# A change to a kernel

A Trainium2 kernel in Tile for eight cores. Each change is traced through the code before it is run; then its result is given, and at the end why.

## The inputs

From the reference program:

~~~python
D_MODEL = 1024
BATCH = 1
SEQ = 512
DEPTH = 2
N_META = 16
HG_HEADS = 8
HG_KDIM = 128
HG_VDIM = 128
HG_WIDTH = HG_HEADS * HG_VDIM
HG_QK_WIDTH = HG_HEADS * HG_KDIM
CHUNK = 16
AT_HEADS = 8
AT_HEAD_DIM = 64
AT_WIDTH = AT_HEADS * 2 * AT_HEAD_DIM
MIX_WIDTH = HG_WIDTH + AT_WIDTH
Q_BLOCK = 128
ROPE_THETA = 10000.0
NORM_EPS = 1e-6
F_FLOOR = 1e-30
IN_COLS = (HG_QK_WIDTH, HG_QK_WIDTH, HG_QK_WIDTH, HG_WIDTH, HG_WIDTH,
           AT_WIDTH, AT_WIDTH, AT_WIDTH, AT_WIDTH)
IN_WIDTH = 9216
kernel_name = "hymba_hgrn2_diffattn_encoder"
_drawn_inputs = setup_float32
def setup_float32(seed: int = 0) -> dict:
    key = jax.random.key(0)
    ks = jax.random.split(key, 10)
    f32 = jnp.float32
    return {
        "x": jax.random.normal(ks[0], (BATCH, SEQ, D_MODEL), f32),
        "meta_tokens": jax.random.normal(ks[1], (N_META, D_MODEL), f32),
        "norm_g": 1.0 + 0.02 * jax.random.normal(ks[2], (DEPTH, D_MODEL), f32),
        "w_in": jax.random.normal(ks[3], (DEPTH, D_MODEL, IN_WIDTH), f32) * D_MODEL ** -0.5,
        "hg_lb_logits": jax.random.normal(ks[4], (DEPTH, 2, HG_QK_WIDTH), f32),
        "hg_norm_g": 1.0 + 0.02 * jax.random.normal(ks[5], (DEPTH, HG_VDIM), f32),
        "diff_lambda": 0.1 * jax.random.normal(ks[6], (DEPTH, 4, AT_HEAD_DIM), f32),
        "diff_subln_g": 1.0 + 0.02 * jax.random.normal(ks[7], (DEPTH, 2 * AT_HEAD_DIM), f32),
        "w_out": jax.random.normal(ks[8], (DEPTH, MIX_WIDTH, D_MODEL), f32) * MIX_WIDTH ** -0.5,
        "final_norm_g": 1.0 + 0.02 * jax.random.normal(ks[9], (D_MODEL,), f32),
    }
def setup_float32(seed=0):
    import zlib
    import numpy as np
    out = dict(_drawn_inputs(seed))
    spreads = {}
    factors = {'hg_norm_g': 4.737, 'diff_subln_g': 6.23, 'final_norm_g': 2.855}
    for name, (base, spread) in spreads.items():
        noise = np.random.default_rng([zlib.crc32(name.encode()), seed]).standard_normal(out[name].shape)
        drawn = base * np.exp(spread * noise) if base else spread * noise
        out[name] = jnp.asarray(drawn.astype(out[name].dtype))
    for name, factor in factors.items():
        out[name] = (out[name] * factor).astype(out[name].dtype)
    return out
def setup_inputs():
    return {k: jnp.asarray(v).astype(jnp.bfloat16) for k, v in setup_float32(0).items()}
~~~

## The kernel

This version passes the check below. Parts that the changes do not touch are left out, as marked.

~~~python
import math
import numpy as np
import ml_dtypes
from concourse import mybir
import concourse.bass as bass
from concourse.kernels.custom_comms import mesh
BF = mybir.dt.bfloat16
F32 = mybir.dt.float32
U8 = mybir.dt.uint8
I32 = mybir.dt.int32
ALU = mybir.AluOpType
ACTF = mybir.ActivationFunctionType
AX = mybir.AxisListType
GRP = [list(range(8))]
T = 528
NX = 512
PADT = 544
EPS = 1e-6
SLOTS = (1, 2, 0, 5, 6, 3, 7, 4, 8)
QT = [(j * 128, 128) for j in range(4)] + [(512, 16)]
LV = (1, 2, 4, 8, 16)
def input_shard_spec():
    return {}
def _tables():
    pos = np.concatenate([np.arange(16, 528), np.arange(16)]).astype(np.float32)
    inv = (10000.0 ** (-np.arange(0, 64, 2, dtype=np.float32) / 64)).astype(np.float32)
    ang = pos[None, :] * inv[:, None]
    c = np.tile(np.cos(ang), (4, 1)).astype(np.float32)
    s = np.tile(np.sin(ang), (4, 1)).astype(np.float32)
# ... lines 30 to 35 left out
    ident = np.eye(128, dtype=np.float32)
    m4 = (np.arange(128)[:, None] % 32 == np.arange(128)[None, :] % 32).astype(np.float32)
    mats = np.stack([ident, rot, m4], axis=1).astype(ml_dtypes.bfloat16)
    masks = np.zeros((128, 6, 2, 160), np.uint8)
    s_ = np.arange(128)[:, None] % 32
    t_ = np.arange(160)[None, :] % 32
    for i, n in enumerate(LV):
        same = (s_ // (2 * n)) == (t_ // (2 * n))
        f = same & ((s_ // n) % 2 == 0) & ((t_ // n) % 2 == 1)
# ... lines 45 to 47 left out
    masks[:, 5, 0] = s_ == t_
    return cs, mats, masks
def kernel(tc, ins, outs):
    nc = tc.nc
# ... lines 52 to 56 left out
    from contextlib import ExitStack
    with ExitStack() as es:
        P = es.enter_context(tc.sbuf_pool(name="per", bufs=1))
        W2 = es.enter_context(tc.sbuf_pool(name="wk", bufs=2))
        PO = es.enter_context(tc.psum_pool(name="po", bufs=1))
        pp = {}
        PB = es.enter_context(tc.psum_pool(name="pb", bufs=3))
        def psum_phase(kind, tag):
            if pp:
                pp["es"].close()
            pe = pp["es"] = ExitStack()
            if kind == "w":
                pp["b"] = pe.enter_context(tc.psum_pool(name=f"pd{tag}", bufs=2))
                pp["ring"] = [PB]
            else:
                if kind == "o":
                    pp["o"] = pe.enter_context(tc.psum_pool(name=f"po{tag}", bufs=3))
                n = 4 if kind == "s" else 1
                pa = pe.enter_context(tc.psum_pool(name=f"ps{tag}", bufs=n))
                pp["ring"] = [PB] * 3 + [pa] * n
            pp["i"] = 0
        es.callback(lambda: pp["es"].close())
        psum_phase("s", "i")
        def big():
            return pp["b"].tile([128, 1024], F32, name="big")
        def sm(shape=(128, 512), dt=F32):
            pool = pp["ring"][pp["i"] % len(pp["ring"])]
            pp["i"] += 1
            return pool.tile(list(shape), dt, name="sm")
        def lasting_only():
            pp["ring"] = [PB]
        def acc():
            return pp["o"].tile([128, 512], F32, name="ob")
        def acc1():
            return PO.tile([128, 512], F32, name="o")
        dma = nc.sync.dma_start
        dma2 = nc.scalar.dma_start
        def log_tables():
            nc.scalar.preload_act_table_set("natural_log_exp_and_others")
        def tanh_tables():
            nc.scalar.preload_act_table_set("exp_and_others")
        es.enter_context(tc.manual_schedule(engines={mybir.EngineType.PE, mybir.EngineType.Activation}))
        log_tables()
        xn = P.tile([128, 4, 1024], BF, name="xn")
        xm = P.tile([16, 1024], BF, name="xm")
        mats = P.tile([128, 3, 128], BF, name="mats")
        vecs = P.tile([20, 128], BF, name="vecs")
        lbv = P.tile([4, 128], BF, name="lbv")
# ... lines 105 to 111 left out
        W = [[None] * 6 for _ in range(2)]
        masks = P.tile([128, 6, 2, 160], U8, name="masks")
        cst = P.tile([128, 2, T], F32, name="cst")
        def load_w(l):
            src = ins["w_in"][l].rearrange("(k p) c -> p k c", p=128)
            for g in range(5):
                w = P.tile([128, 8, 128], BF, name=f"w{l}_{g}")
# ... lines 119 to 127 left out
            w = P.tile([128, 8, 4, 128], BF, name=f"w{l}_n")
# ... lines 129 to 132 left out
        lamv = P.tile([128, 2, 4, 64], BF, name="lamv")
        dma(out=lamv[:].rearrange("p a b c -> p (a b c)"),
            in_=ins["diff_lambda"][:, :, :].rearrange("a b c -> (a b c)").unsqueeze(0).to_broadcast([128, 512]))
        xom = P.tile([16, 128], BF, name="xom")
        dma(out=xom[:], in_=ins["meta_tokens"][:, bass.ds(pid * 128, 128)])
        res0 = P.tile([128, 2, 256], BF, name="res0")
        for c in range(2):
            for g in range(4):
                dma(out=res0[32 * g:32 * g + 32, c, :], in_=ins["x"][0][bass.ds(pid * 32 + 256 * c, 32), 256 * g:256 * g + 256])
        wo = [None, None]
        def load_wo(l, gate=None):
            wo[l] = P.tile([128, 16, 1024], BF, name=f"wo{l}")
            src = ins["w_out"][l].rearrange("(k p) c -> p k c", p=128)
            for q in range(4):
                if gate is not None:
                    nc.gpsimd.tensor_copy(wo[l][0:1, 4 * q, 0:1], gate)
                dma(out=wo[l][:, 4 * q:4 * q + 4, :], in_=src[:, 4 * q:4 * q + 4, :])
        wo0c = P.tile([128, 16, 128], BF, name="wo0c")
# ... lines 151 to 154 left out
        for nm_, v in (("g1t", ins["norm_g"][1]), ("fgt", ins["final_norm_g"])):
            t = P.tile([128, 256], BF, name=nm_)
# ... lines 157 to 161 left out
        halft = P.tile([128, 1], F32, name="half")
        nc.vector.memset(halft[:], 0.5)
        epst = P.tile([128, 1], F32, name="epst")
        nc.vector.memset(epst[:], EPS)
        def rsqrt(ss, nrow, ncol, denom, tag):
            y = P.tile([128, ncol], F32, name=f"ry{tag}")
            y = y[0:nrow, :]
            nc.scalar.activation(y, ss, ACTF.Ln, scale=1.0 / denom, bias=epst[0:nrow, :])
            nc.scalar.activation(y, y, ACTF.Exp, scale=-0.5)
            return y
        def newton_rsqrt(ss, nrow, ncol, denom, tag):
            v = P.tile([128, ncol], F32, name=f"nv{tag}")
            y = P.tile([128, ncol], F32, name=f"ny{tag}")
            a = P.tile([128, ncol], F32, name=f"na{tag}")
            it = P.tile([128, ncol], I32, name=f"ni{tag}")
            v, y, a, it = v[0:nrow, :], y[0:nrow, :], a[0:nrow, :], it[0:nrow, :]
            nc.vector.tensor_scalar(v, ss, 1.0 / denom, EPS, op0=ALU.mult, op1=ALU.add)
            nc.vector.tensor_scalar(it, v.bitcast(I32), 1, None, op0=ALU.logical_shift_right)
            nc.vector.tensor_scalar(y.bitcast(I32), it, -1, 0x5F3759DF, op0=ALU.mult, op1=ALU.add)
            for _ in range(2):
                nc.vector.scalar_tensor_tensor(a, y, -0.5, y, op0=ALU.mult, op1=ALU.mult)
                nc.vector.tensor_tensor(a, a, v, op=ALU.mult)
                nc.vector.scalar_tensor_tensor(y, a, 1.5, y, op0=ALU.add, op1=ALU.mult)
            return y
        zz = P.tile([128, 512], BF, name="zz")
        nc.gpsimd.memset(zz[:], 0.0)
        def warm(n, cols=512):
            ps = sm()
            for _ in range(n):
                nc.tensor.matmul(ps[:, 0:cols], zz[:, 0:128], zz[:, 0:cols], start=True, stop=True)
        warm(13)
        uxs = [None, None]
        def new_ux(c):
            return P.tile([128, 8, 256], BF, name=f"ux{c}")
        def new_um():
            return P.tile([128, 8, 16], BF, name="um")
        vt = P.tile([128, 20], F32, name="vt")
        vt_ps = sm((128, 1024), BF)
        nc.tensor.transpose(vt_ps[:, 0:20], vecs[:], ident[0:20, 0:20])
        nc.vector.tensor_copy(vt[:], vt_ps[:, 0:20])
        ssx = P.tile([128, 4], F32, name="ssx")
        Dx = P.tile([128, 4, 128], BF, name="Dx")
        rxs = [None, None]
        def xsq(j):
            jk = W2.tile([128, 1024], BF, name="jkx")
            if j != 1:
                nc.scalar.activation(jk[:], xn[:, j, :], ACTF.Square, accum_out=ssx[:, j:j + 1])
            else:
                nc.vector.scalar_tensor_tensor(jk[:], xn[:, j, :], 1.0, xn[:, j, :], op0=ALU.mult, op1=ALU.mult, accum_out=ssx[:, j:j + 1])
        def xrs(c):
            rx = rsqrt(ssx[:, 2 * c:2 * c + 2], 128, 2, 1024.0, f"x{c}")
            for j in (2 * c, 2 * c + 1):
                nc.vector.tensor_scalar(Dx[:, j, :], ident, rx[:, j % 2:j % 2 + 1], None, op0=ALU.mult)
        def xtr(c):
            uxs[c] = new_ux(c)
            for j in (2 * c, 2 * c + 1):
                sl = slice(128 * (j % 2), 128 * (j % 2) + 128)
                for h in range(2):
                    ps = sm()
                    for k in range(4):
                        nc.tensor.matmul(ps[:, 128 * k:128 * k + 128], xn[:, j, (4 * h + k) * 128:(4 * h + k) * 128 + 128], Dx[:, j, :], start=True, stop=True)
                    nv = 4 if h == 0 else 2
                    nc.vector.tensor_tensor(uxs[c][:, 4 * h:4 * h + nv, sl], ps[:, 0:128 * nv].rearrange("p (k t) -> p k t", k=nv),
# ... lines 225 to 237 left out
        jk = W2.tile([128, 1024], BF, name="jkx")
        ssm0 = P.tile([16, 1], F32, name="ssm0")
        nc.vector.scalar_tensor_tensor(jk[0:16, :], xm[:], 1.0, xm[:], op0=ALU.mult, op1=ALU.mult, accum_out=ssm0[:])
        rxm = newton_rsqrt(ssm0[:], 16, 1, 1024.0, "xm")
        Dm = P.tile([16, 16], BF, name="Dm")
        nc.vector.tensor_scalar(Dm[:], ident[0:16, 0:16], rxm, None, op0=ALU.mult)
        def meta_u(src, D, l):
            um_ = new_um()
            mps = sm()
            for k in range(8):
                nc.tensor.matmul(mps[:, 16 * k:16 * k + 16], src[:, k * 128:k * 128 + 128], D[:], start=True, stop=True)
            nc.vector.tensor_tensor(um_[:], mps[:, 0:128].rearrange("p (k t) -> p k t", k=8),
                                    vt[:, 8 * l:8 * l + 8].unsqueeze(2).to_broadcast([128, 8, 16]), op=ALU.mult)
            return um_
        lbd = P.tile([128, 2], F32, name="lbd")
        av = P.tile([128, 3, 2], F32, name="av")
        lam_init = [0.8 - 0.6 * math.exp(-0.3 * l) for l in range(2)]
        gains = P.tile([128, 2, 2], F32, name="gains")
# ... lines 256 to 258 left out
        nlam = P.tile([128, 2], F32, name="nlam")
        ldot = P.tile([128, 4], F32, name="ldot")
        lprod = P.tile([128, 64], F32, name="lprod")
        lexp = P.tile([128, 2, 2], F32, name="lexp")
        m4f = P.tile([128, 128], F32, name="m4f")
        identf = P.tile([128, 128], F32, name="identf")
        h1 = P.tile([128, 2, 256], F32, name="h1")
        def late_setup():
            lb_ps = sm((128, 1024), BF)
            nc.tensor.transpose(lb_ps[:, 0:4], lbv[:], ident[0:4, 0:4])
            lbt = P.tile([128, 4], F32, name="lbt")
# ... lines 270 to 285 left out
        XP = P.tile([128, 2, PADT], BF, name="XP")
        XS = P.tile([128, 2, PADT], BF, name="XS")
        q0 = P.tile([128, PADT], BF, name="q0")
# ... lines 289 to 291 left out
        KF, QG = XS[:, 0, :], XS[:, 1, :]
        QF, KG = XP[:, 0, :], XP[:, 1, :]
        qks = {g: P.tile([128, PADT], BF, name=f"qr{g}") for g in (3, 4)}
        nc.gpsimd.memset(qks[3][:, T:PADT], 0.0)
        sos = [P.tile([128, 2, 5], F32, name=f"so{l}") for l in range(2)]
        for so_ in sos:
            nc.gpsimd.memset(so_[:], 1.0)
        SEG = ((0, 256), (256, T))
        SC = ((0, 1), (2, 3, 4))
        def cstart(c, g):
            return 128 * c + 32 * g if c < 4 else 512
        def layer(l, uxs, um):
            nq = 5 if l == 0 else 4
            def projT(g, s):
                ps = sm()
                for k in range(8):
                    nc.tensor.matmul(ps[:, 0:256], W[l][g][:, k, :], uxs[s][:, k, :], start=(k == 0), stop=(k == 7))
                if s == 1:
                    for k in range(8):
                        nc.tensor.matmul(ps[:, 256:272], W[l][g][:, k, :], um[0][:, k, :], start=(k == 0), stop=(k == 7))
                return ps
            Tt = P.tile([128, 2, T], F32, name="T1_")
            kdst = (XS[:, 0, :], XP[:, 1, :])
            def hg_gate(d, s):
# ... lines 316 to 318 left out
                th = W2.tile([128, 272], F32, name="th")
# ... lines 320 to 327 left out
            def hg_q(s):
                a0, a1 = SEG[s]
                ps = projT(2, s)
                nc.scalar.copy(q0[:, a0:a1], ps[:, 0:a1 - a0])
                nc.vector.tensor_tensor(XP[:, 0, a0:a1], q0[:, a0:a1], Tt[:, 0, a0:a1], op=ALU.mult)
                nc.gpsimd.tensor_tensor(XS[:, 1, a0:a1], q0[:, a0:a1], Tt[:, 1, a0:a1], op=ALU.mult)
            hs = {}
            def update(s, n, Tc):
                a0 = SEG[s][0]
                L = (SEG[s][1] if n <= 8 else a0 + 256) - a0
                nb = L // n
                xb = XP[:, :, a0:a0 + L].rearrange("p a (b h n) -> p a b h n", h=2, n=n)[:, :, :, 1, :]
                xa = XS[:, :, a0:a0 + L].rearrange("p a (b h n) -> p a b h n", h=2, n=n)[:, :, :, 0, :]
                tv = Tc[:, :, 0:nb].rearrange("p a (b h) -> p a b h", h=2)
                shp = [128, 2, nb // 2, n]
                if n < 128:
                    nc.vector.tensor_tensor(xb, xb, tv[:, :, :, 0].unsqueeze(3).to_broadcast(shp), op=ALU.mult)
                    nc.gpsimd.tensor_tensor(xa, xa, tv[:, :, :, 1].unsqueeze(3).to_broadcast(shp), op=ALU.mult)
                else:
                    for d in range(2):
                        nc.vector.tensor_scalar(xb[:, d, 0, :], xb[:, d, 0, :], tv[:, d, 0, 0:1], None, op0=ALU.mult)
                        nc.vector.tensor_scalar(xa[:, d, 0, :], xa[:, d, 0, :], tv[:, d, 0, 1:2], None, op0=ALU.mult)
                Tn = P.tile([128, 2, nb // 2], F32, name=f"T{2 * n}_{s}")
                nc.vector.tensor_tensor(Tn[:], tv[:, :, :, 0], tv[:, :, :, 1], op=ALU.mult)
                return Tn
            def hg_levels(s):
# ... lines 354 to 356 left out
                Sc = P.tile([128, 2, w], BF, name=f"Sc{s}")
# ... lines 358 to 366 left out
                Tc = Tt[:, :, SEG[s][0]:SEG[s][1]]
                for i, n in enumerate(LV):
                    pc = sm()
                    for d, (k_, q_) in enumerate(((KF, QF), (KG, QG))):
                        for ci, c in enumerate(cs_):
                            for g in range(4):
                                b = cstart(c, g)
                                o = w * d + 32 * ci
                                nc.tensor.matmul(pc[32 * g:32 * g + 32, o:o + 32], k_[:, b:b + 32], q_[:, b:b + 32],
                                                 start=True, stop=True, tile_position=(0, 32 * g))
                    Tn = update(s, n, Tc)
                    nc.vector.copy_predicated(Sc[:], masks[:, i, :, 0:w], pc[:, 0:2 * w].rearrange("p (a b) -> p a b", a=2))
                    Tc = Tn
                    yield
                o0 = 256 * s
                hs["Sd", s] = P.tile([128, 256], BF, name=f"Sds{s}")
                Sds = hs["Sd", s][:].rearrange("p (j t) -> p j t", j=2)
                for n in (32, 64):
                    Sd = sm()
                    for j in js:
                        for b in range(64 // n):
# ... lines 388 to 390 left out
                            nc.tensor.matmul(Sd[a0:a0 + n, cb - o0:cb - o0 + n], KF[:, ca:ca + n], QF[:, cb:cb + n],
                                             start=True, stop=True, tile_position=(0, a0))
                            nc.tensor.matmul(Sd[b0:b0 + n, ca - o0:ca - o0 + n], KG[:, cb:cb + n], QG[:, ca:ca + n],
                                             start=True, stop=True, tile_position=(0, b0))
                    if n == 32:
                        for ji in range(2):
                            for d in range(2):
                                for g in range(4):
                                    o = Sd[32 * g:32 * g + 32, 128 * ji + 32 * g:128 * ji + 32 * g + 32]
                                    nc.tensor.matmul(o, ident[:, 32 * g:32 * g + 32], Sc[:, d, 32 * ji:32 * ji + 32],
                                                     start=(d == 0), stop=(d == 1), tile_position=(0, 32 * g))
                    Tc = update(s, n, Tc)
                    Sdr = Sd[:, 0:256].rearrange("p (j t) -> p j t", j=2)
                    for h in range(2):
# ... lines 405 to 407 left out
                if l == 0 and s == 1:
                    hs["mm"] = P.tile([16, 16], BF, name="Smm")
                    nc.gpsimd.tensor_tensor(hs["mm"][:], Sc[0:16, 0, 64:80], Sc[0:16, 1, 64:80], op=ALU.add)
                S1p = sm()
                for i in js:
                    j = i ^ 1
                    k_, q_ = (KF, QF) if i < j else (KG, QG)
                    nc.tensor.matmul(S1p[:, 128 * i - o0:128 * i - o0 + 128], k_[:, 128 * i:128 * i + 128], q_[:, 128 * j:128 * j + 128], start=True, stop=True)
                hs["T", s] = update(s, 128, Tc)
                hs["S1", s] = P.tile([128, 256], BF, name=f"S1s{s}")
                nc.scalar.copy(hs["S1", s][:], S1p[:, 0:256])
                yield
            def hg_cross():
                hs["S2"] = P.tile([128, 1024], BF, name="S2s")
                for hf in range(2):
                    S2p = sm()
                    for i in (2 * hf, 2 * hf + 1):
                        j0 = 2 if hf == 0 else 0
                        k_, q_ = (KF, QF) if hf == 0 else (KG, QG)
                        nc.tensor.matmul(S2p[:, 256 * (i % 2):256 * (i % 2) + 256], k_[:, 128 * i:128 * i + 128], q_[:, 128 * j0:128 * j0 + 256], start=True, stop=True)
                    (nc.scalar.copy if hf else nc.vector.tensor_copy)(hs["S2"][:, 512 * hf:512 * hf + 512], S2p[:])
                for d in range(2 if l == 0 else 1):
                    nc.vector.tensor_scalar(XP[:, d, 256:512], XP[:, d, 256:512], hs["T", 0][:, d, 0:1], None, op0=ALU.mult)
                yield
                Smf_p = sm()
                nc.tensor.matmul(Smf_p[0:16, :], KF[:, 512:528], QF[:, 0:512], start=True, stop=True)
                hs["mf"] = P.tile([16, 512], BF, name="Smf")
                nc.scalar.copy(hs["mf"][:], Smf_p[0:16, :])
                if l == 0:
                    Smb_p = sm()
                    for i in range(4):
                        nc.tensor.matmul(Smb_p[:, 16 * i:16 * i + 16], KG[:, 128 * i:128 * i + 128], QG[:, 512:528], start=True, stop=True)
                    hs["mb"] = P.tile([128, 64], BF, name="Smb")
                    nc.scalar.copy(hs["mb"][:], Smb_p[:, 0:64])
                yield
            qk = {g: qks[g] for g in (3, 4)}
            def rope_proj(g, s):
# ... lines 445 to 447 left out
                qc = W2.tile([128, 272], BF, name="qc")
                qs = W2.tile([128, 272], BF, name="qs")
                if g == 3 and s == 0:
                    qf = W2.tile([128, 272], F32, name="qf")
# ... lines 452 to 456 left out
                eng.tensor_tensor(qs[:, 0:n], src[:, 0:n], cst[:, 1, a0:a1], op=ALU.mult)
                return g, s, qc, qs
            def rope_mix(g, s, qc, qs):
                a0, a1 = SEG[s]
                n = a1 - a0
                pr = sm()
                nc.tensor.matmul(pr[:, 0:n], ident, qc[:, 0:n], start=True, stop=False)
                nc.tensor.matmul(pr[:, 0:n], rot, qs[:, 0:n], start=False, stop=True)
                nc.scalar.activation(qk[g][:, a0:a1], pr[:, 0:n], ACTF.Copy, scale=0.125 if g == 3 else 1.0)
            V = P.tile([128, 5, 2, 128], BF, name="V")
            G = P.tile([128, 5, 2, 128], BF, name="G")
            wn = W[l][5]
            def nat(j, part):
                ps = sm()
                for k in range(8):
                    nc.tensor.matmul(ps[:, 0:256], uxs[j // 2][:, k, 128 * (j % 2):128 * (j % 2) + 128], wn[:, k, 2 * part:2 * part + 2, :].rearrange("p a b -> p (a b)"),
                                     start=(k == 0), stop=(k == 7))
                src = ps[:, 0:256]
                if part == 0:
                    nc.scalar.copy(V[:, j, :, :].rearrange("p a b -> p (a b)"), src)
                else:
                    sg = W2.tile([128, 256], F32, name="sg")
                    nc.scalar.activation(sg[:], src, ACTF.Tanh, scale=0.5)
                    nc.vector.scalar_tensor_tensor(G[:, j, :, :].rearrange("p a b -> p (a b)"), sg[:], 1.0, src, op0=ALU.add, op1=ALU.mult)
            def nat_meta():
                ps = sm()
                gs = range(4) if l == 0 else range(2)
                for k in range(8):
# ... lines 485 to 488 left out
                if l == 0:
                    for g in range(2):
                        src = ps[64 + 32 * g:80 + 32 * g, 0:128]
                        sg = W2.tile([128, 256], F32, name="sg")
                        nc.scalar.activation(sg[0:16, 0:128], src, ACTF.Tanh, scale=0.5)
                        nc.vector.scalar_tensor_tensor(G[0:16, 4, g, :], sg[0:16, 0:128], 1.0, src, op0=ALU.add, op1=ALU.mult)
            rp = {}
            lev = [None, None]
            def op_g0(s): hg_gate(0, s)
            def op_g1(s): hg_gate(1, s)
            def op_q(s):
                hg_q(s)
                lev[s] = hg_levels(s)
            def op_r3(s): rp[3, s] = rope_proj(3, s)
            def op_r4(s): rp[4, s] = rope_proj(4, s)
            def op_m3(s): rope_mix(*rp[3, s])
            def op_m4(s): rope_mix(*rp[4, s])
            def op_s(s): next(lev[s])
            def op_V(j): nat(j, 0)
            def op_G(j): nat(j, 1)
            def op_um(_): um.append(meta_u(xm, Dm, 0) if l == 0 else meta_u(umn[0], ident[0:16, 0:16], 1))
            def op_nm(_): nat_meta()
            def op_late(_): late_setup()
            hgx = hg_cross()
            def op_x(_): next(hgx)
            ops = dict(g0=op_g0, g1=op_g1, q=op_q, r3=op_r3, r4=op_r4, m3=op_m3, m4=op_m4, s=op_s, V=op_V, G=op_G, um=op_um, nm=op_nm,
                       late=op_late, x=op_x)
            if l == 0:
                plan = """g0:0 g1:0 q:0 r3:0 s:0 um:1 g0:1 s:0 g1:1 s:0 q:1 s:0 r4:0 s:1 s:0 r3:1 s:1 s:0 V:0 m3:0 r4:1 s:1 s:0 V:1 m4:0 s:1 s:0 G:0 m3:1 G:1 s:1
                    m4:1 late:0 s:1 G:2 b:0 s:1 nm:0 s:1 G:3"""
                plan2 = """S:4 e0:4 x:0 V:2 S:0 x:0 e0:0 e1:0 V:3 Tr:4 ev:4 S:1 ho:0 e0:1 e1:1 PV:4 Tr:0 ev:0 hq:0 S:2 PV:0 e0:2 e1:2 log:0
                    Tr:1 ev:1 fH:0 S:3 PV:1 e0:3 e1:3 tH:0 Tr:2 ev:2 fA:0"""
                plan3 = "PV:2 tA:0 Tr:3 ev:3 PV:3 fB:0 mx:0 p0:0 pA:0"
            else:
                plan = """g0:0 g1:0 q:0 r3:0 s:0 r4:0 s:0 m3:0 G:0 s:0 m4:0 G:1 s:0 V:0 s:0 V:1 s:0 s:0 s:0 um:1 g0:1 g1:1 q:1 r3:1
                    s:1 r4:1 s:1 m3:1 G:2 s:1 m4:1 G:3 s:1 b:0 nm:0 s:1 V:2 s:1"""
                plan2 = """S:0 e0:0 e1:0 s:1 V:3 s:1 S:1 x:0 e0:1 e1:1 x:0 Tr:0 ev:0 ho:0 S:2 PV:0 e0:2 e1:2 hq:0 log:0
                    Tr:1 ev:1 S:3 PV:1 fH:0 e0:3 e1:3 tH:0 Tr:2 ev:2 fA:0"""
                plan3 = "PV:2 tA:0 Tr:3 ev:3 PV:3 fB:0 p0:0 pA:0"
            ops["b"] = lambda _: lasting_only()
            ops["log"] = lambda _: log_tables()
            if l:
                psum_phase("s", f"a{l}")
            for i_, o in enumerate(plan.split()):
                nm_, v_ = o.split(":")
                ops[nm_](int(v_))
                if i_ == 0:
                    yield
            psum_phase("w", f"b{l}")
            qr, kr = qk[3], qk[4]
            so = sos[l]
            oas = {0: acc1()}
            OM = P.tile([16, 2, 128], F32, name="OM")
            at = {}
            def S(j):
                t0, n = QT[j]
                e = at[j] = {}
                if j == 4:
                    ps = big()
                    e["ps"] = [ps]
                    for c in range(2):
                        for a, b in ((0, 512), (512, 528)):
                            nc.tensor.matmul(ps[32 * c:32 * c + 32, a:b], qr[64 * c:64 * c + 64, 512:544], kr[64 * c:64 * c + 64, a:b], start=True, stop=True,
                                             tile_position=(64 * c, 32 * c))
                    n = 64
                else:
                    e["ps"] = [big(), big()]
                    for c in range(2):
                        for a, b in ((0, 512), (512, 528)):
                            nc.tensor.matmul(e["ps"][c][0:n, a:b], qr[64 * c:64 * c + 64, t0:t0 + n], kr[64 * c:64 * c + 64, a:b], start=True, stop=True,
                                             tile_position=(64 * c, 0))
                e["n"] = n
                for nm_ in ("sums", "nm", "rr"):
                    e[nm_] = W2.tile([128, 2], F32, name=nm_)
                e["D"] = W2.tile([128, 2, 128], BF, name="D")
                e["P"] = [W2.tile([128, T], BF, name=f"p{c}") for c in range(len(e["ps"]))]
            def soft(j, c):
                e = at[j]
                n = e["n"]
                ps, nm, sums, rr, D = e["ps"][c], e["nm"], e["sums"], e["rr"], e["D"]
                nc.vector.reduce_max(nm[0:n, c:c + 1], ps[0:n, 0:T], axis=AX.X, negate=True)
                nc.scalar.activation(e["P"][c][0:n, :], ps[0:n, 0:T], ACTF.Exp, bias=nm[0:n, c:c + 1], accum_out=sums[0:n, c:c + 1])
                if j == 4:
                    nc.vector.reciprocal(rr[0:64, 0:1], sums[0:64, 0:1])
                    sel = mats[:, 2, 0:16]
                    nc.vector.tensor_scalar(D[0:32, 0, 0:16], sel[0:32, :], rr[0:32, 0:1], None, op0=ALU.mult)
                    nc.vector.tensor_scalar(D[32:64, 0, 0:16], sel[32:64, :], rr[32:64, 0:1], nlam[32:64, l:l + 1], op0=ALU.mult, op1=ALU.mult)
                elif c == 1:
                    nc.vector.reciprocal(rr[:], sums[:])
                    eng = nc.vector if j == 3 else nc.gpsimd
                    eng.tensor_scalar(D[:, 0, :], ident, rr[:, 0:1], None, op0=ALU.mult)
                    eng.tensor_scalar(D[:, 1, :], ident, rr[:, 1:2], nlam[:, l:l + 1], op0=ALU.mult, op1=ALU.mult)
            def Tr(j):
                e = at[j]
                n, pn, D = e["n"], QT[j][1], e["D"]
                nP = len(e["P"])
                ptp = e["ptp"] = sm()
                for kt in range(4):
                    for c in range(nP):
                        nc.tensor.matmul(ptp[:, 128 * kt:128 * kt + pn], e["P"][c][0:n, 128 * kt:128 * kt + 128], D[0:n, c, 0:pn], start=(c == 0), stop=(c == nP - 1))
                ptp2 = e["ptp2"] = oas[0][:, 384:512]
                for c in range(nP):
                    nc.tensor.matmul(ptp2[0:16, 0:pn], e["P"][c][0:n, 512:528], D[0:n, c, 0:pn], start=(c == 0), stop=(c == nP - 1))
            def ev(j):
                e = at[j]
                pn = QT[j][1]
                src = e["ptp"][:].rearrange("p (a b) -> p a b", a=4)
                pts = e["pts"] = P.tile([128, 4, 128], BF, name=f"pts{j}")
                nc.vector.tensor_copy(pts[:, 0:3, 0:pn], src[:, 0:3, 0:pn])
                nc.scalar.copy(pts[:, 3, 0:pn], src[:, 3, 0:pn])
                pts2 = e["pts2"] = P.tile([16, 128], BF, name=f"pts2{j}")
                nc.scalar.copy(pts2[:, 0:pn], e["ptp2"][0:16, 0:pn])
            def PV(j):
                e = at[j]
                pn = QT[j][1]
                i = 0 if j == 4 else j // 2
                if i not in oas:
                    oas[i] = acc()
                o = oas[i][:, 128 * (j % 2):128 * (j % 2) + 128] if j < 4 else oas[0][0:16, 256:384]
                for kt in range(4):
                    nc.tensor.matmul(o, e["pts"][:, kt, 0:pn], V[:, kt, 1, :], start=(kt == 0), stop=False)
                nc.tensor.matmul(o, e["pts2"][:, 0:pn], V[0:16, 4, 1, :], start=False, stop=True)
                if j == 4:
                    nc.scalar.copy(OM[:, 1, :], o)
                sq_acc(o, pn, 1, j)
            def sq_acc(o, n, half, j):
                jk = W2.tile([128, 128], BF, name="jk")
                nc.scalar.activation(jk[0:n, :], o, ACTF.Square, accum_out=so[0:n, half, j:j + 1])
            def hg_out():
                oh = sm()
                for j in range(4):
                    o = oh[:, 128 * j:128 * j + 128]
                    s, jj = j // 2, j % 2
                    nc.tensor.matmul(o, hs["Sd", s][:, 128 * jj:128 * jj + 128], V[:, j, 0, :], start=True, stop=False)
                    nc.tensor.matmul(o, hs["S1", s][:, 128 * (1 - jj):128 * (1 - jj) + 128], V[:, j ^ 1, 0, :], start=False, stop=False)
                    for i in ((2, 3) if j < 2 else (0, 1)):
                        nc.tensor.matmul(o, hs["S2"][:, 256 * i + 128 * jj:256 * i + 128 * jj + 128], V[:, i, 0, :], start=False, stop=False)
                    nc.tensor.matmul(o, hs["mf"][:, 128 * j:128 * j + 128], V[0:16, 4, 0, :], start=False, stop=True)
                om = None
                if l == 0:
                    om = sm()[0:16, 0:128]
                    for i in range(4):
                        nc.tensor.matmul(om, hs["mb"][:, 16 * i:16 * i + 16], V[:, i, 0, :], start=(i == 0), stop=False)
                    nc.tensor.matmul(om, hs["mm"][:], V[0:16, 4, 0, :], start=False, stop=True)
                return oh, om
            def hg_sq(oh, om):
                for j in range(4):
                    sq_acc(oh[:, 128 * j:128 * j + 128], 128, 0, j)
                if l == 0:
                    nc.scalar.copy(OM[:, 0, :], om)
                    sq_acc(om, 16, 0, 4)
            def finish(O, half, js, name):
                y = rsqrt(so[:, half, js[0]:js[-1] + 1], 128, len(js), 128.0, f"o{name}")
                M = P.tile([128, len(js), 128], BF, name=f"M{name}")
                for i, j in enumerate(js):
                    nc.vector.scalar_tensor_tensor(M[:, i, :], O[:, 128 * i:128 * i + 128], y[:, i:i + 1], G[:, j, half, :], op0=ALU.mult, op1=ALU.mult)
                def rest():
                    tp = sm((128, 1024), BF)
                    for i in range(len(js)):
                        nc.tensor.transpose(tp[:, 128 * i:128 * i + 128], M[:, i, :], ident)
                    nh = len(js) // 2
                    mx = P.tile([128, 8, nh, 32], BF, name=f"mx{name}")
                    nc.scalar.activation(mx[:].rearrange("p r h t -> p h r t"),
                                         tp[:, 0:256 * nh].rearrange("p (h r t) -> p h r t", h=nh, r=8), ACTF.Copy, scale=gains[:, l, half:half + 1])
                    r = P.tile([128, 8, 32 * nh], BF, name=f"r{name}")
                    mesh.tile_mesh_alltoall_device(tc, r[:], mx[:].rearrange("p r h t -> p r (h t)"), replica_groups=GRP)
                    return r
                return rest
            def meta_mix():
                y = rsqrt(so[0:16, :, 4:5].rearrange("p a b -> p (a b)"), 16, 2, 128.0, "mm")
                Mm = P.tile([16, 2, 128], BF, name="Mm")
                tpm = sm((128, 1024), BF)
                for half in range(2):
                    nc.vector.scalar_tensor_tensor(Mm[:, half, :], OM[:, half, :], y[:, half:half + 1], G[0:16, 4, half, :], op0=ALU.mult, op1=ALU.mult)
                    nc.tensor.transpose(tpm[:, 16 * half:16 * half + 16], Mm[:, half, :], ident[0:16, 0:16])
                mxm = P.tile([128, 2, 16], BF, name="mxm")
                nc.vector.tensor_tensor(mxm[:], tpm[:, 0:32].rearrange("p (a b) -> p a b", a=2),
                                        gains[:, l, :].unsqueeze(2).to_broadcast([128, 2, 16]), op=ALU.mult)
                evm = P.tile([128, 8, 32], BF, name="evm")
                mesh.tile_mesh_allgather_device(tc, evm[:], mxm[:].rearrange("p a b -> p (a b)"), "R p f -> S p R f", replica_groups=GRP)
                return evm
            def out_start(c):
                pf = acc() if c else acc1()
                if l == 0:
                    nc.tensor.matmul(pf[:, 0:256], ident, res0[:, c, :], start=True, stop=False)
                else:
                    nc.tensor.matmul(pf[:, 0:256], identf[:], h1[:, c, :], start=True, stop=False)
                return pf
            def out_half(pf, ev, half, c):
                for r in range(8):
                    for g in range(4):
                        nc.tensor.matmul(pf[32 * g:32 * g + 32, 0:256], ev[:, r, 32 * c:32 * c + 32], wo[l][:, 8 * half + r, 256 * g:256 * g + 256],
                                         start=False, stop=(half == 1 and r == 7), tile_position=(0, 32 * g))
            R = {}
            ops["S"] = S
            ops["e0"] = lambda j: soft(j, 0)
            ops["e1"] = lambda j: soft(j, 1)
            ops["Tr"], ops["ev"], ops["PV"] = Tr, ev, PV
            def op_ho(_): R["oh"], R["om"] = hg_out()
            def op_hq(_): hg_sq(R["oh"], R["om"])
            def op_fA(_): R["fA"] = finish(oas[0], 1, (0, 1), "A")
            def op_fB(_): R["fB"] = finish(oas[1], 1, (2, 3), "B")
            def op_fH(_): R["fH"] = finish(R["oh"], 0, (0, 1, 2, 3), "H")
            def op_t(x):
                def f(_): R["r" + x] = R["f" + x]()
                return f
            def op_mx(_): R["evm"] = meta_mix()
            def op_p0(_):
                R["pf0"] = out_start(0)
                out_half(R["pf0"], R["rH"], 0, 0)
            def op_pA(_): out_half(R["pf0"], R["rA"], 1, 0)
            ops.update(p0=op_p0, pA=op_pA, ho=op_ho, hq=op_hq, fA=op_fA, fB=op_fB, fH=op_fH, tA=op_t("A"), tB=op_t("B"), tH=op_t("H"), mx=op_mx)
            for o in plan2.split():
                nm_, v_ = o.split(":")
                ops[nm_](int(v_))
            psum_phase("o", f"c{l}")
            for o in plan3.split():
                nm_, v_ = o.split(":")
                ops[nm_](int(v_))
            R.update(start=out_start, outp=out_half, tB=R["fB"])
            yield R
        umn = []
        def meta_out(evm):
            pm = sm()
            for i in range(16):
                half, r = i // 8, i % 8
                nc.tensor.matmul(pm[0:16, 0:128], evm[:, r, 16 * half:16 * half + 16], wo0c[:, i, :], start=(i == 0), stop=(i == 15))
            hm = P.tile([16, 128], F32, name="hm")
            nc.vector.tensor_tensor(hm[:], pm[0:16, 0:128], xom[:], op=ALU.add)
            hma = P.tile([16, 8, 128], F32, name="hma")
            mesh.tile_mesh_allgather_device(tc, hma[:], hm[:], "R p f -> S p R f", replica_groups=GRP)
            hmf = hma[:].rearrange("p a b -> p (a b)")
            jk = W2.tile([128, 1024], BF, name="jkx")
            ssm = P.tile([16, 1], F32, name="ssm")
            nc.vector.scalar_tensor_tensor(jk[0:16, :], hmf, 1.0, hmf, op0=ALU.mult, op1=ALU.mult, accum_out=ssm[:])
            ym = newton_rsqrt(ssm[:], 16, 1, 1024.0, "m")
            umn.append(P.tile([16, 1024], BF, name="umn"))
            nc.vector.tensor_scalar(umn[0][:], hmf, ym, None, op0=ALU.mult)
        def n_sq(pf, tag):
            jk = W2.tile([128, 256], BF, name="jkf")
            fs = P.tile([128, 1], F32, name=f"fs{tag}")
            nc.scalar.activation(jk[:], pf[:, 0:256], ACTF.Square, accum_out=fs[:])
            return fs
        def n_sum(fs):
            fps = sm()
            nc.tensor.matmul(fps[:, 0:1], m4f[:], fs[:], start=True, stop=True)
            return fps
        def n_scale(pf, fps, gtile, tag):
            fr = rsqrt(fps[:, 0:1], 128, 1, 1024.0, f"f{tag}")
            ob = P.tile([128, 256], BF, name=f"ob{tag}")
            nc.vector.scalar_tensor_tensor(ob[:], pf[:, 0:256], fr, gtile[:], op0=ALU.mult, op1=ALU.mult)
            return ob
        def gather_u(c, pf, ob):
            nc.vector.tensor_copy(h1[:, c, :], pf[:, 0:256])
            tp = sm((128, 1024), BF)
            for b in range(2):
                nc.tensor.transpose(tp[:, 128 * b:128 * b + 128], ob[:, 128 * b:128 * b + 128], ident)
            us = P.tile([128, 8, 32], BF, name=f"us{c}")
            nc.scalar.copy(us[:].rearrange("p (g b) t -> p b g t", b=2), tp[:, 0:256].rearrange("p (b g t) -> p b g t", b=2, g=4))
            uxs1[c] = new_ux(c)
            mesh.tile_mesh_allgather_device(tc, uxs1[c][:], us[:], "R p k t -> S p k (R t)", replica_groups=GRP)
        oev = P.tile([128, 2, 8, 256], BF, name="xn")
        def emit(c, pf, ob):
            mesh.tile_mesh_allgather_device(tc, oev[:, c, :, :], ob[:], "R p f -> S p R f", replica_groups=GRP)
            orr = outs[0][0][256 * c:256 * c + 256, :].rearrange("(r t) c -> t r c", r=8)
            for g in range(4):
                (dma2 if g % 2 and c else dma)(out=orr[:, :, 256 * g:256 * g + 256], in_=oev[32 * g:32 * g + 32, c, :, :])
        def finish_layer(l, lay, use, nxt):
            R = next(lay)
            pf0 = R["pf0"]
            fs0 = n_sq(pf0, "0")
            pf1 = R["start"](1)
            R["outp"](pf1, R["rH"], 0, 1)
            fps0 = n_sum(fs0)
            rB = R["tB"]()
            ob0 = n_scale(pf0, fps0, gt[l], "0")
            use(0, pf0, ob0)
            R["outp"](pf1, rB, 1, 0)
            fs1 = n_sq(pf1, "1")
            fps1 = n_sum(fs1)
            if l == 0:
                meta_out(R["evm"])
            ob1 = n_scale(pf1, fps1, gt[l], "1")
            use(1, pf1, ob1)
            nxt()
        uxs1 = [None, None]
        lay0 = layer(0, uxs, [])
        next(lay0)
        lay1 = layer(1, uxs1, [])
        def begin1():
            tanh_tables()
            next(lay1)
        finish_layer(0, lay0, gather_u, begin1)
        load_wo(1, uxs1[1][0:1, 0, 0:1])
        finish_layer(1, lay1, emit, lambda: None)
~~~

## The check

Each version is built for the chip and then run in the instruction-level simulator with its race detector on. The run must end, and the outputs must be finite and agree with the reference within bounds. A version can fail by a data race, a semaphore race, a deadlock, NaN or inf, wrong values, a read of memory that it has not written, or a refusal by the build. The simulator fills memory that was never written with NaN and refuses most reads of bytes that still belong to an earlier tile. Tile gives a tile its slot at its first write; tiles of one tag take their slots in the order in which the code first writes them, while other ready work may be reordered; a deadlock over slots is found when the kernel is built. The race detector takes semaphore waits and drains, with what follows from them, as order. Queue order serves between TensorE's matmuls and transposes, except in the row-tile case below; on another engine it does not order a compute instruction's write after an earlier compute instruction's read, whatever the distance. It also counts as data races, when nothing orders them, two engines on one PSUM bank and 32-partition quadrant, reads included; two matmuls from different row tiles of one tiling mode into one bank and quadrant; and two Pool instructions in which different Q7 cores both read or both write the same 16 partitions, the cores being counted from each operand's start partition. A wait on an engine's compute instruction covers its earlier compute instructions. Most reads of SBUF or PSUM bytes last written under another tensor's name are refused, padding included.

## Change 1, to the kernel above

~~~diff
--- before.py
+++ after.py
@@ -60,35 +60,27 @@
         W2 = es.enter_context(tc.sbuf_pool(name="wk", bufs=2))
         PO = es.enter_context(tc.psum_pool(name="po", bufs=1))
         pp = {}
+        PX = es.enter_context(tc.psum_pool(name="px", bufs=1))
         PB = es.enter_context(tc.psum_pool(name="pb", bufs=3))
         def psum_phase(kind, tag):
             if pp:
                 pp["es"].close()
             pe = pp["es"] = ExitStack()
-            if kind == "w":
-                pp["b"] = pe.enter_context(tc.psum_pool(name=f"pd{tag}", bufs=2))
-                pp["ring"] = [PB]
-            else:
-                if kind == "o":
-                    pp["o"] = pe.enter_context(tc.psum_pool(name=f"po{tag}", bufs=3))
-                n = 4 if kind == "s" else 1
-                pa = pe.enter_context(tc.psum_pool(name=f"ps{tag}", bufs=n))
-                pp["ring"] = [PB] * 3 + [pa] * n
+            pa = pp["b"] = pe.enter_context(tc.psum_pool(name=f"p{kind}{tag}", bufs=1 if kind == "w" else 3))
+            pp["ring"] = [PB] if kind == "w" else [PB] * 3 + [pa] * 3 + [PX]
             pp["i"] = 0
         es.callback(lambda: pp["es"].close())
         psum_phase("s", "i")
-        def big():
-            return pp["b"].tile([128, 1024], F32, name="big")
         def sm(shape=(128, 512), dt=F32):
             pool = pp["ring"][pp["i"] % len(pp["ring"])]
             pp["i"] += 1
             return pool.tile(list(shape), dt, name="sm")
         def lasting_only():
             pp["ring"] = [PB]
-        def acc():
-            return pp["o"].tile([128, 512], F32, name="ob")
         def acc1():
             return PO.tile([128, 512], F32, name="o")
+        def accx():
+            return PX.tile([128, 512], F32, name="sm")
         dma = nc.sync.dma_start
         dma2 = nc.scalar.dma_start
         def log_tables():
@@ -516,15 +508,13 @@
             if l == 0:
                 plan = """g0:0 g1:0 q:0 r3:0 s:0 um:1 g0:1 s:0 g1:1 s:0 q:1 s:0 r4:0 s:1 s:0 r3:1 s:1 s:0 V:0 m3:0 r4:1 s:1 s:0 V:1 m4:0 s:1 s:0 G:0 m3:1 G:1 s:1
                     m4:1 late:0 s:1 G:2 b:0 s:1 nm:0 s:1 G:3"""
-                plan2 = """S:4 e0:4 x:0 V:2 S:0 x:0 e0:0 e1:0 V:3 Tr:4 ev:4 S:1 ho:0 e0:1 e1:1 PV:4 Tr:0 ev:0 hq:0 S:2 PV:0 e0:2 e1:2 log:0
-                    Tr:1 ev:1 fH:0 S:3 PV:1 e0:3 e1:3 tH:0 Tr:2 ev:2 fA:0"""
-                plan3 = "PV:2 tA:0 Tr:3 ev:3 PV:3 fB:0 mx:0 p0:0 pA:0"
+                plan2 = """S:4 e0:4 x:0 V:2 S:0 x:0 e0:0 e1:0 V:3 Tr:4 ev:4 S:1 ho:0 e0:1 e1:1 PV:4 Tr:0 ev:0 hq:0 log:0 S:2 PV:0 e0:2 e1:2 fH:0
+                    Tr:1 ev:1 S:3 PV:1 tH:0 e0:3 fA:0 e1:3 tA:0 Tr:2 ev:2 PV:2 Tr:3 ev:3 p0:0 PV:3 fB:0 pA:0"""
             else:
                 plan = """g0:0 g1:0 q:0 r3:0 s:0 r4:0 s:0 m3:0 G:0 s:0 m4:0 G:1 s:0 V:0 s:0 V:1 s:0 s:0 s:0 um:1 g0:1 g1:1 q:1 r3:1
                     s:1 r4:1 s:1 m3:1 G:2 s:1 m4:1 G:3 s:1 b:0 nm:0 s:1 V:2 s:1"""
                 plan2 = """S:0 e0:0 e1:0 s:1 V:3 s:1 S:1 x:0 e0:1 e1:1 x:0 Tr:0 ev:0 ho:0 S:2 PV:0 e0:2 e1:2 hq:0 log:0
-                    Tr:1 ev:1 S:3 PV:1 fH:0 e0:3 e1:3 tH:0 Tr:2 ev:2 fA:0"""
-                plan3 = "PV:2 tA:0 Tr:3 ev:3 PV:3 fB:0 p0:0 pA:0"
+                    Tr:1 ev:1 fH:0 S:3 PV:1 tH:0 e0:3 fA:0 e1:3 tA:0 Tr:2 ev:2 PV:2 Tr:3 ev:3 p0:0 PV:3 fB:0 pA:0"""
             ops["b"] = lambda _: lasting_only()
             ops["log"] = lambda _: log_tables()
             if l:
@@ -538,23 +528,26 @@
             qr, kr = qk[3], qk[4]
             so = sos[l]
             oas = {0: acc1()}
+            accs = accx()
+            oas[1] = accs[:, 256:512]
+            R = {"big": pp["b"].tile([128, 1536], F32, name="big")}
             OM = P.tile([16, 2, 128], F32, name="OM")
             at = {}
             def S(j):
                 t0, n = QT[j]
                 e = at[j] = {}
+                big = R["big"]
                 if j == 4:
-                    ps = big()
-                    e["ps"] = [ps]
+                    e["ps"] = [big[:, 0:T]]
                     for c in range(2):
                         for a, b in ((0, 512), (512, 528)):
-                            nc.tensor.matmul(ps[32 * c:32 * c + 32, a:b], qr[64 * c:64 * c + 64, 512:544], kr[64 * c:64 * c + 64, a:b], start=True, stop=True,
+                            nc.tensor.matmul(big[32 * c:32 * c + 32, a:b], qr[64 * c:64 * c + 64, 512:544], kr[64 * c:64 * c + 64, a:b], start=True, stop=True,
                                              tile_position=(64 * c, 32 * c))
                     n = 64
                 else:
-                    e["ps"] = [big(), big()]
-                    for c in range(2):
-                        for a, b in ((0, 512), (512, 528)):
+                    e["ps"] = [big[:, 0:T], big[:, 1008:1536]]
+                    for c, cuts in enumerate(((0, 512, 528), (0, 16, 528))):
+                        for a, b in zip(cuts, cuts[1:]):
                             nc.tensor.matmul(e["ps"][c][0:n, a:b], qr[64 * c:64 * c + 64, t0:t0 + n], kr[64 * c:64 * c + 64, a:b], start=True, stop=True,
                                              tile_position=(64 * c, 0))
                 e["n"] = n
@@ -602,8 +595,6 @@
                 e = at[j]
                 pn = QT[j][1]
                 i = 0 if j == 4 else j // 2
-                if i not in oas:
-                    oas[i] = acc()
                 o = oas[i][:, 128 * (j % 2):128 * (j % 2) + 128] if j < 4 else oas[0][0:16, 256:384]
                 for kt in range(4):
                     nc.tensor.matmul(o, e["pts"][:, kt, 0:pn], V[:, kt, 1, :], start=(kt == 0), stop=False)
@@ -668,7 +659,7 @@
                 mesh.tile_mesh_allgather_device(tc, evm[:], mxm[:].rearrange("p a b -> p (a b)"), "R p f -> S p R f", replica_groups=GRP)
                 return evm
             def out_start(c):
-                pf = acc() if c else acc1()
+                pf = acc1() if c else accs
                 if l == 0:
                     nc.tensor.matmul(pf[:, 0:256], ident, res0[:, c, :], start=True, stop=False)
                 else:
@@ -679,7 +670,6 @@
                     for g in range(4):
                         nc.tensor.matmul(pf[32 * g:32 * g + 32, 0:256], ev[:, r, 32 * c:32 * c + 32], wo[l][:, 8 * half + r, 256 * g:256 * g + 256],
                                          start=False, stop=(half == 1 and r == 7), tile_position=(0, 32 * g))
-            R = {}
             ops["S"] = S
             ops["e0"] = lambda j: soft(j, 0)
             ops["e1"] = lambda j: soft(j, 1)
@@ -692,20 +682,15 @@
             def op_t(x):
                 def f(_): R["r" + x] = R["f" + x]()
                 return f
-            def op_mx(_): R["evm"] = meta_mix()
             def op_p0(_):
                 R["pf0"] = out_start(0)
                 out_half(R["pf0"], R["rH"], 0, 0)
             def op_pA(_): out_half(R["pf0"], R["rA"], 1, 0)
-            ops.update(p0=op_p0, pA=op_pA, ho=op_ho, hq=op_hq, fA=op_fA, fB=op_fB, fH=op_fH, tA=op_t("A"), tB=op_t("B"), tH=op_t("H"), mx=op_mx)
+            ops.update(p0=op_p0, pA=op_pA, ho=op_ho, hq=op_hq, fA=op_fA, fB=op_fB, fH=op_fH, tA=op_t("A"), tB=op_t("B"), tH=op_t("H"),)
             for o in plan2.split():
                 nm_, v_ = o.split(":")
                 ops[nm_](int(v_))
-            psum_phase("o", f"c{l}")
-            for o in plan3.split():
-                nm_, v_ = o.split(":")
-                ops[nm_](int(v_))
-            R.update(start=out_start, outp=out_half, tB=R["fB"])
+            R.update(start=out_start, outp=out_half, tB=R["fB"], meta_mix=meta_mix)
             yield R
         umn = []
         def meta_out(evm):
@@ -757,19 +742,20 @@
             R = next(lay)
             pf0 = R["pf0"]
             fs0 = n_sq(pf0, "0")
+            rB = R["tB"]()
+            fps0 = n_sum(fs0)
             pf1 = R["start"](1)
             R["outp"](pf1, R["rH"], 0, 1)
-            fps0 = n_sum(fs0)
-            rB = R["tB"]()
             ob0 = n_scale(pf0, fps0, gt[l], "0")
             use(0, pf0, ob0)
+            evm = R["meta_mix"]() if l == 0 else None
             R["outp"](pf1, rB, 1, 0)
             fs1 = n_sq(pf1, "1")
             fps1 = n_sum(fs1)
-            if l == 0:
-                meta_out(R["evm"])
             ob1 = n_scale(pf1, fps1, gt[l], "1")
             use(1, pf1, ob1)
+            if l == 0:
+                meta_out(evm)
             nxt()
         uxs1 = [None, None]
         lay0 = layer(0, uxs, [])
~~~

### Trace

1. The diff in order.
   - Pools: `PX`, one bank, tag "sm", is added. `psum_phase` now opens one pool `pp["b"]`, with bufs 3 for "s" and 1 for "w". The "s" ring is PB×3, pa×3, PX. `big()` and `acc()` go; `accx()` gives a PX tile of tag "sm".
   - Plans: `plan3` is folded into `plan2` in both layers, `mx` leaves the plan, and `p0:0` now stands before `PV:3`.
   - Attention setup: `accs = accx()`, `oas[1] = accs[:, 256:512]`, and one `big` tile of [128, 1536] F32 held in `R`.
   - `S(j)`: component 0 goes to `big[:, 0:T]`, component 1 to `big[:, 1008:1536]`, with cuts (0,512,528) and (0,16,528).
   - `PV`: the lazy `acc()` is removed.
   - `out_start`: `pf = acc1() if c else accs`.
   - `R = {}` moves up; the "o" phase is removed; `meta_mix` is exported.
   - `finish_layer`: `tB` goes before `n_sum`, `meta_mix` comes after `use(0)`, and `meta_out` comes after `use(1)`.

2. Does PSUM fit? Phase "s": PO 1 + PX 1 + PB 3 + pa 3 = 8 banks. Phase "w": 1 + 1 + 3, plus big at 1536·4 = 6144 bytes = 3 banks, again 8. The vt and transpose tiles are [128,1024] BF = 2048 bytes, one bank, so the PX tag keeps its size. It fits exactly.

3. Can slots deadlock in PX and PO? In layer 0 `accs` is first written by `PV:2`, after all ring tiles of PX, because `b:0` put the ring back to PB. Its last reads are in `n_scale` and in `gather_u`'s `h1` copy, before `begin1` opens the layer 1 ring. PO: `oas[0]` is last touched by `Tr:3`/`ev:3` through `ptp2`, and `pf1 = acc1()` is first written later, in `finish_layer`. PE follows program order, and every reader of the old tile stands earlier. No cycle is seen.

4. PB with three slots in phase "w", layer 0: the ptp of `Tr:4` ends at `ev:4`; `ho:0` takes oh and om; `Tr:0` takes a third. `hq` ends om and `fH` ends oh, before `Tr:1`. Layer 1 has ptp0, oh and ptp1, with `fH` right after `ev:1`. In `finish_layer` the live ones are fps0, then tB's tp, then the transpose of `gather_u`; at most three are held, each read by instructions already traced. This closes.

5. Does any matmul of `S` cross a bank? Banks of big are columns 0–511, 512–1023 and 1024–1535. Component 0: 0:512 lies in bank 0 and 512:528 in bank 1. Component 1 starts at 1008: its piece 0:16 is 1008:1024, in bank 1, and 16:528 is 1024:1536, in bank 2, 512 columns. Each matmul stays in one bank, so the split is legal on size. The columns 512:528 and 1008:1024 are disjoint.

6. But bank 1 is now written by both components. Is that ordered? Take layer 0, `S:0`: n = 128, t0 = 0. The PE sequence is:
   - c=0: `big[0:128, 0:512]`, K = partitions 0–63, `tile_position=(0, 0)`, bank 0;
   - c=0: `big[0:128, 512:528]`, tile (0,0), bank 1, quadrants 0–3;
   - c=1: `big[0:128, 1008:1024]`, K = partitions 64–127, `tile_position=(64, 0)`, bank 1, quadrants 0–3;
   - c=1: `big[0:128, 1024:1536]`, tile (64,0), bank 2.

   The second and third are adjacent, with 64-row tiles of one mode at row tile 0 and row tile 64, and write the same bank in all four quadrants. The Trainium skill's PSUM page says that different row tiles may not access one bank at the same time and that software must order them. Its measurement gives a collision error or wrong sums for that case.

7. Might some wait separate those two? They have no data dependence on each other, since their columns are disjoint. Anything the third must wait for (reads of big by `soft(4, 0)`) is a wait on the vector or scalar engine for older reads. Such a wait says nothing about the second matmul's completion. Between these two TensorE instructions the framework leaves queue order only, and the check does not accept that across row tiles of one mode in one bank and quadrant. Nothing in `S` puts an instruction of another engine between them. The pair is unordered on every schedule, since PE is under `manual_schedule`.

8. Did the earlier layout have this? For `j < 4` it took two `big()` tiles of [128,1024], two banks each, so the components never shared a bank there. For `j == 4` both components still write `big[32c:32c+32, ...]` in the same banks, but in quadrant 0 and quadrant 1, which differ. So `S:4` is clean, and `S:0` is the first place where the shared bank 1 meets across row tiles. It repeats for `S:1`, `S:2`, `S:3` and in layer 1.

9. Next, accumulation in `accs`. `p0:0` issues `start=True` on `pf[:, 0:256]`, then 32 matmuls with `start=False` for the half of `rH`. Next `PV:3` writes `oas[1][:, 128:256]`, which is `accs[:, 384:512]`, and its kt = 0 has `start=True`. By the PSUM page that clears the written bits of the whole 2 KiB bank on all four quadrants, columns 0:256 included. Then `pA:0` runs `out_half` with `start=False`: its r = 0 matmuls find clear bits and overwrite, and r = 1 to 7 add. The residual (`res0` or `h1`) and the whole `rH` half are lost from pf0. On a chip that gives finite wrong values in both layers; in the run it comes only after the accesses of step 6.

10. Is `PV:2` harmed by `p0`? Its group is closed by `stop=True` before `p0:0`, and clearing bits keeps its data, so `fB` reads sound values.

11. Remaining moves. `fA` after `PV:1` reads `oas[0]` columns 0:256, which the later `ptp2` at 384:512 does not touch. `Exp` and `Ln` both sit in the table set loaded by `log:0`. `meta_mix` runs after `OM` and `so` are written (`PV:4`, `hq:0`), and `evm` is set before `meta_out(evm)`. `umn` is filled before `nxt()`, while `um:1` of layer 1 comes later. `accs` in `n_sq` is read at 0:256, written by `p0`/`pA`. All close.

12. Weighing: two faults stand. The unordered writes from row tiles 0 and 64 into big's bank 1 come first, in `S:0` of layer 0, and do not depend on timing under the detector's rule. The erased partial sum in pf0 is also certain. The forecast is a data race of the PSUM kind.

Verdict before the run: it fails with a data race (chance of passing: 2 in 100).

### Result

The version failed with a data race.

~~~text
concourse.bass_interp.WorkerRaceCondition: Worker process crashed during simulation: 1 (exit code 1), 2 (exit code 1), 3 (exit code 1), 4 (exit code 1), 5 (exit code 1), 6 (exit code 1), 7 (exit code 1), 8 (exit code 1)
Worker 1 raised bass_rust.PsumBankConflict: PSUM bank conflict (core 0): PE WRITE(big_1104) and the earlier PE WRITE(big_1104) both use PSUM bank 6, partitions 0-31, and nothing orders them: the earlier instruction is PE instruction #1166 and engine PE is only synchronized with PE instructions through #1138. PSUM collision: two Tensor Engine matmuls from different row tiles (stationary operands at SBUF partitions 0 and 64, tiling mode 64x128) write the same PSUM bank quadrant (partitions 0-127 and 0-127) without ordering. The PE array runs different row tiles of one tiling mode concurrently; o [cut]
Prior Instruction I-1142 :  PE Matmult out=[dt.float32@big_1104_set+512:[[1536, 128], [1, 16]]] in=[dt.bfloat16@qr4_341_set+512:[[544, 64], [1, 16]], dt.bfloat16@qr3_340_set:[[544, 64], [1, 128]]] start_tensor_calc=True stop_tensor_calc=True tile_size=(64, 128) tile_position=(0, 0) ldweights=False  layer=timed_kernel
Current Instruction I-1143 :  PE Matmult out=[dt.float32@big_1104_set+1008:[[1536, 128], [1, 16]]] in=[dt.bfloat16@qr4_341_set+34816:[[544, 64], [1, 16]], dt.bfloat16@qr3_340_set+34816:[[544, 64], [1, 128]]] start_tensor_calc=True stop_tensor_calc=True tile_size=(64, 128) tile_position=(64, 0) ldweights=False  layer=timed_kernel
Prior Instruction Traceback:
File "kernel.py", line 767, in kernel
finish_layer(0, lay0, gather_u, begin1)
File "kernel.py", line 742, in finish_layer
R = next(lay)
File "kernel.py", line 692, in layer
ops[nm_](int(v_))
File "kernel.py", line 551, 
~~~

## Trying a fix

Steps 6 and 7 found it: I-1142 and I-1143 are their second and third matmuls, writing `big_1104` at +512 and +1008 in PSUM bank 6 from stationary partitions 0 and 64; PE was synchronized only through #1138. Step 9's erased `pf0` sum is mended too.

~~~diff
--- before.py
+++ after.py
@@ -286,4 +286,5 @@
         qks = {g: P.tile([128, PADT], BF, name=f"qr{g}") for g in (3, 4)}
         nc.gpsimd.memset(qks[3][:, T:PADT], 0.0)
+        nc.vector.memset(qks[4][0:64, T:PADT], 0.0)
         sos = [P.tile([128, 2, 5], F32, name=f"so{l}") for l in range(2)]
         for so_ in sos:
@@ -510,10 +511,10 @@
                     m4:1 late:0 s:1 G:2 b:0 s:1 nm:0 s:1 G:3"""
                 plan2 = """S:4 e0:4 x:0 V:2 S:0 x:0 e0:0 e1:0 V:3 Tr:4 ev:4 S:1 ho:0 e0:1 e1:1 PV:4 Tr:0 ev:0 hq:0 log:0 S:2 PV:0 e0:2 e1:2 fH:0
-                    Tr:1 ev:1 S:3 PV:1 tH:0 e0:3 fA:0 e1:3 tA:0 Tr:2 ev:2 PV:2 Tr:3 ev:3 p0:0 PV:3 fB:0 pA:0"""
+                    Tr:1 ev:1 S:3 PV:1 tH:0 e0:3 fA:0 e1:3 tA:0 Tr:2 ev:2 PV:2 Tr:3 ev:3 PV:3 fB:0 p0:0 pA:0"""
             else:
                 plan = """g0:0 g1:0 q:0 r3:0 s:0 r4:0 s:0 m3:0 G:0 s:0 m4:0 G:1 s:0 V:0 s:0 V:1 s:0 s:0 s:0 um:1 g0:1 g1:1 q:1 r3:1
                     s:1 r4:1 s:1 m3:1 G:2 s:1 m4:1 G:3 s:1 b:0 nm:0 s:1 V:2 s:1"""
                 plan2 = """S:0 e0:0 e1:0 s:1 V:3 s:1 S:1 x:0 e0:1 e1:1 x:0 Tr:0 ev:0 ho:0 S:2 PV:0 e0:2 e1:2 hq:0 log:0
-                    Tr:1 ev:1 fH:0 S:3 PV:1 tH:0 e0:3 fA:0 e1:3 tA:0 Tr:2 ev:2 PV:2 Tr:3 ev:3 p0:0 PV:3 fB:0 pA:0"""
+                    Tr:1 ev:1 fH:0 S:3 PV:1 tH:0 e0:3 fA:0 e1:3 tA:0 Tr:2 ev:2 PV:2 Tr:3 ev:3 PV:3 fB:0 p0:0 pA:0"""
             ops["b"] = lambda _: lasting_only()
             ops["log"] = lambda _: log_tables()
@@ -527,4 +528,5 @@
             psum_phase("w", f"b{l}")
             qr, kr = qk[3], qk[4]
+            nc.vector.tensor_copy(kr[64:128, T:PADT], kr[64:128, 0:16])
             so = sos[l]
             oas = {0: acc1()}
@@ -549,6 +551,9 @@
                     for c, cuts in enumerate(((0, 512, 528), (0, 16, 528))):
                         for a, b in zip(cuts, cuts[1:]):
-                            nc.tensor.matmul(e["ps"][c][0:n, a:b], qr[64 * c:64 * c + 64, t0:t0 + n], kr[64 * c:64 * c + 64, a:b], start=True, stop=True,
-                                             tile_position=(64 * c, 0))
+                            if b == 16:
+                                nc.tensor.matmul(e["ps"][c][0:n, a:b], qr[:, t0:t0 + n], kr[:, T:PADT], start=True, stop=True)
+                            else:
+                                nc.tensor.matmul(e["ps"][c][0:n, a:b], qr[64 * c:64 * c + 64, t0:t0 + n], kr[64 * c:64 * c + 64, a:b], start=True, stop=True,
+                                                 tile_position=(64 * c, 0))
                 e["n"] = n
                 for nm_ in ("sums", "nm", "rr"):
~~~

For j < 4, bank 1 of `big` now gets a 64-row matmul at row 0 and a full 128-row one, never two row tiles of one mode; zeros in rows 0–63 of `kr[:, T:PADT]` leave component 1's product unchanged. The padding needs no new space. `PV:3` now precedes `p0:0`, so no start clears an open sum. Remaining risk: how the detector treats a change of tiling mode, and faults hidden behind the early stop. Passing is likelier than not. Chance of passing: 82 in 100.

The patched version passed the check.

The run confirms that the check passes with all four hunks applied; it was not run on a chip. No hunk was tested alone, so the move of `p0:0` is supported by the code only. The patch cures the conflict: `S` still packs both components into three banks, but the small piece of component 1 now contracts over all 128 rows. It gives up the placement of `p0:0` ahead of `PV:3`, and of `fB:0` too.

## Why change 1 failed

The deciding rule is in the Trainium skill's PSUM page: matmuls from different row tiles of one tiling mode must not write one bank and quadrant unordered. Before the change, `e["ps"] = [big(), big()]` gave each component two banks of its own.

A chip would be harmed: the skill's measurement gives error 1004 from 4 fp32 columns per matmul upward, and these two pieces have 16 each.

The trace in hindsight. Step 6 decided it, naming the exact pair, tiles and bank; step 7 holds that no wait separates them. The message bears both out.

Step 4 has one false order: "the live ones are fps0, then tB's tp". The changed code runs `rB = R["tB"]()` before `fps0 = n_sum(fs0)`, so tp comes first; the count of three is unaffected.

The second fault, step 9, holds against the code, but no run showed its effect. The patched version lacks it: `PV:3` and `fB:0` stand before `p0:0` in both layers, so no group starts in the bank of `accs` between `p0:0` and `pA:0`.

To carry over. When matmuls from different row tiles of one tiling mode write one PSUM tile, work out the bank and the quadrants of each piece, since disjoint columns in a shared bank and quadrant still collide unless a wait or an explicit drain orders the writes. Check too whether a `start=True` in a shared bank and quadrant falls inside another group's open accumulation.
